# A change to a kernel

A Trainium2 kernel in Tile. Each change is traced through the code before it is run; then its result is given, and at the end why.

## The inputs

From the reference program:

~~~python
D_MODEL = 1024
BATCH = 1
SEQ = 512
DEPTH = 1
N_META = 16
POOL_WIDTH = D_MODEL
POOL_GROUPS = 4
POOL_GROUP_DIM = POOL_WIDTH // POOL_GROUPS
POOL_WINDOWS = (2, 4, 8, 16)
SSM_EXPAND = 2
D_INNER = SSM_EXPAND * D_MODEL
SSM_HEAD_DIM = 64
SSM_HEADS = D_INNER // SSM_HEAD_DIM
SSM_GROUPS = 8
HEADS_PER_GROUP = SSM_HEADS // SSM_GROUPS
D_STATE = 128
CONV_WIDTH = 4
CHUNK = 128
D_XBC = D_INNER + 2 * SSM_GROUPS * D_STATE
D_FF = 4 * D_MODEL
N_BRANCHES = 2
EPS = 1e-5
OFF_POOL = 0
OFF_Z = OFF_POOL + POOL_WIDTH
OFF_XBC = OFF_Z + D_INNER
OFF_DT = OFF_XBC + D_XBC
OFF_GATE = OFF_DT + SSM_HEADS
IN_COLS = OFF_GATE + N_BRANCHES * D_MODEL
kernel_name = "hybrid_pool_ssd_gated_parallel"
_drawn_inputs = setup_inputs
def setup_inputs(seed: int = 0) -> dict:
    key = jax.random.key(seed)
    ks = jax.random.split(key, 24)
    f32 = jnp.float32
    nrm = lambda k, shape, s: jax.random.normal(k, shape, f32) * s
    dt_init = jnp.exp(jax.random.uniform(ks[9], (DEPTH, SSM_HEADS), f32, np.log(1e-3), np.log(1e-1)))
    return {
        "x": nrm(ks[0], (BATCH, SEQ, D_MODEL), 1.0),
        "meta_tokens": nrm(ks[1], (N_META, D_MODEL), 1.0),
        "mix_norm_w": 1.0 + nrm(ks[2], (DEPTH, D_MODEL), 0.02),
        "w_in": nrm(ks[3], (DEPTH, D_MODEL, IN_COLS), D_MODEL ** -0.5),
        "b_gate": nrm(ks[4], (DEPTH, N_BRANCHES * D_MODEL), 0.02),
        "pool_w_group": nrm(ks[5], (DEPTH, POOL_GROUPS, POOL_GROUP_DIM, POOL_GROUP_DIM), POOL_GROUP_DIM ** -0.5),
        "pool_scale": 1.0 + nrm(ks[6], (DEPTH, POOL_WIDTH), 0.02),
        "w_pool_up": nrm(ks[7], (DEPTH, POOL_WIDTH, D_MODEL), POOL_WIDTH ** -0.5),
        "conv_w": nrm(ks[8], (DEPTH, CONV_WIDTH, D_XBC), CONV_WIDTH ** -0.5),
        "conv_b": nrm(ks[10], (DEPTH, D_XBC), 0.02),
        "dt_bias": dt_init + jnp.log(-jnp.expm1(-dt_init)),
        "a_log": jnp.log(jax.random.uniform(ks[11], (DEPTH, SSM_HEADS), f32, 1.0, 16.0)),
        "d_skip": 1.0 + nrm(ks[12], (DEPTH, SSM_HEADS), 0.02),
        "ssd_norm_w": 1.0 + nrm(ks[13], (DEPTH, D_INNER), 0.02),
        "w_ssd_out": nrm(ks[14], (DEPTH, D_INNER, D_MODEL), D_INNER ** -0.5),
        "w_o": nrm(ks[15], (DEPTH, D_MODEL, D_MODEL), D_MODEL ** -0.5),
        "mlp_norm_w": 1.0 + nrm(ks[16], (DEPTH, D_MODEL), 0.02),
        "w_ff1": nrm(ks[17], (DEPTH, D_MODEL, D_FF), D_MODEL ** -0.5),
        "w_ff2": nrm(ks[18], (DEPTH, D_FF, D_MODEL), 0.5 * D_FF ** -0.5),
        "final_norm_w": 1.0 + nrm(ks[19], (D_MODEL,), 0.02),
    }
def setup_inputs(seed=0):
    import zlib
    import numpy as np
    out = dict(_drawn_inputs(seed))
    spreads = {}
    factors = {'mix_norm_w': 3.344,
     'b_gate': 8.0,
     'pool_scale': 6.852,
     'conv_b': 24.968,
     'd_skip': 64.0,
     'ssd_norm_w': 48.392,
     'mlp_norm_w': 16.776,
     'final_norm_w': 8.091}
    for name, (base, spread) in spreads.items():
        noise = np.random.default_rng([zlib.crc32(name.encode()), seed]).standard_normal(out[name].shape)
        drawn = base * np.exp(spread * noise) if base else spread * noise
        out[name] = __import__('jax').numpy.asarray(drawn.astype(out[name].dtype))
    for name, factor in factors.items():
        out[name] = (out[name] * factor).astype(out[name].dtype)
    return out
~~~

## The kernel

This version passes the check below. Parts that the changes do not touch are left out, as marked.

~~~python
from contextlib import ExitStack
import numpy as np
import concourse.bass as bass
from concourse import mybir
from concourse._compat import with_exitstack
from concourse.masks import make_identity
F32 = mybir.dt.float32
F32R = mybir.dt.float32r
AF = mybir.ActivationFunctionType
ALU = mybir.AluOpType
P = 128
D = 1024
SEQ = 512
NM = 16
L = SEQ + NM
HALF = L // 2
NK = D // P
G = 8
R = 4
HEADS = 32
HEAD = 64
DI = 2048
FF = 4096
EPS = 1e-5
WIN = (2, 4, 8, 16)
OFF_Z = 1024
OFF_XBC = 3072
OFF_DT = 7168
OFF_GATE = 7200
V_MIX, V_BG, V_PS, V_CW, V_CB, V_DS, V_SN, V_MN, V_DTB, V_AL = (
# ... lines 31 to 37 stand in the diff
WARM = 9
MQ = 80
@with_exitstack
def kernel_body(ctx: ExitStack, tc, xT, x, w, vec, fnw, out):
    nc = tc.nc
    act, dve, pe, pool = nc.scalar, nc.vector, nc.tensor, nc.gpsimd
    const = ctx.enter_context(tc.tile_pool(name="const", bufs=1, side="left"))
    wp = ctx.enter_context(tc.tile_pool(name="wp", bufs=4, side="left"))
    dram = ctx.enter_context(tc.tile_pool(name="dram", bufs=1, space=bass.MemoryType.DRAM))
    psa = ctx.enter_context(tc.tile_pool(name="psa", bufs=2, space=bass.MemoryType.PSUM))
    psb = ctx.enter_context(tc.tile_pool(name="psb", bufs=4, space=bass.MemoryType.PSUM))
    nblk = [0]
    def block_tiles():
        b = nblk[0]
        nblk[0] += 1
        return (b, wp.tile([P, 1024], F32, tag="raw", name=f"raw{b}", bufs=3),
                wp.tile([P, 1024], F32R, tag="whi", name=f"whi{b}"),
                wp.tile([P, 1024], F32R, tag="wlo", name=f"wlo{b}"))
    def block_part(t, c):
        b, raw, hi, lo = t
        nc.sync.dma_start(raw[:, c], w[b, :, c])
        act.copy(hi[:, c], raw[:, c])
        dve.tensor_tensor(lo[:, c], raw[:, c], hi[:, c].bitcast(F32), op=ALU.subtract)
    ahead = []
    depth = [0]
    def block():
        while len(ahead) <= depth[0]:
            ahead.append(block_tiles())
            block_part(ahead[-1], slice(0, 1024))
        return ahead.pop(0)[2:]
    def units():
        while True:
            hi, lo = block()
            for j in range(NK):
                yield hi[:, j * P : (j + 1) * P], lo[:, j * P : (j + 1) * P]
    def mm3(ps, a, b, first, last):
        (ah, al), (bh, bl) = a, b
        pe.matmul(ps, ah, bh, start=first, stop=False)
        pe.matmul(ps, ah, bl, start=False, stop=False)
        pe.matmul(ps, al, bh, start=False, stop=last)
    ident = const.tile([P, P], F32, name="ident")
    make_identity(nc, ident)
    ones_r = const.tile([P, P], F32R, name="ones_r")
    ones_f = const.tile([P, P], F32, name="ones_f")
    dve.memset(ones_f, 1.0)
    dve.tensor_copy(ones_r, ones_f)
    tri = const.tile([P, P], F32, name="tri")
    pool.affine_select(out=tri, in_=ones_f, compare_op=ALU.is_ge, fill=0.0, base=0,
                       pattern=[[1, P]], channel_multiplier=-1)
    sel = const.tile([P, 2, P], F32, name="sel")
    dve.tensor_copy(sel[:, 0, :], ident[:, P - 1 : P].to_broadcast([P, P]))
    dve.tensor_copy(sel[:, 1, :], ident[:, NM - 1 : NM].to_broadcast([P, P]))
    eps = const.tile([P, 1], F32, name="eps")
    dve.memset(eps, EPS)
    vs = const.tile([P, V_N], F32, name="vs")
    nc.scalar.dma_start(vs, vec)
    def col(off, i, n=P):
        return vs[:n, off + i : off + i + 1]
    dtok = const.tile([P, 2, 4, HEADS], F32, name="dtok")
    dtm = const.tile([NM, 2, HEADS], F32, name="dtm")
    dec = const.tile([P, 4, HEADS], F32, name="dec")
    cdec = const.tile([P, 4, HEADS], F32, name="cdec")
    decm = const.tile([NM, HEADS], F32, name="decm")
    u_stack = ExitStack()
    up = u_stack.enter_context(tc.tile_pool(name="up", bufs=1, side="left"))
    uh = [up.tile([P, 64 + SEQ], F32R, name=f"uh{k}")[:, 64 - NM :] for k in range(NK)]
    ul = [up.tile([P, 64 + SEQ], F32R, name=f"ul{k}")[:, 64 - NM :] for k in range(NK)]
    gc_stack = ExitStack()
    gc = gc_stack.enter_context(tc.tile_pool(name="gc", bufs=2, side="left", reuse_waits="tile"))
    bm = gc.tile([MQ, P], F32R, name="bm", bufs=1)
    xm = gc.tile([MQ, R, HEAD], F32R, name="xm", bufs=1)
    dve.tensor_scalar(bm, ones_f[:MQ], 0.0, None, op0=ALU.mult)
    for i in range(2):
        dve.tensor_scalar(xm[:, 2 * i : 2 * i + 2, :].rearrange("p r d -> p (r d)"), ones_f[:MQ], 0.0, None,
                          op0=ALU.mult)
    m1p = ctx.enter_context(tc.tile_pool(name="m1p", bufs=1, side="right", reuse_waits="tile"))
    m1 = [m1p.tile([P, SEQ], F32, tag=f"m1_{d}", name=f"m1_{d}") for d in range(NK)]
    def psum2(name):
        return psa.tile([P, 1024], F32, tag="mm", name=name)
    def psum1(name):
        return psb.tile([P, 512], F32, tag="s", name=name)
    def proj_step(outs, k, wblk, rhs):
        wh, wl = (t[:, k * P : (k + 1) * P] for t in wblk)
        for o, c in outs:
            pe.matmul(o, wh, rhs[0][k][:, c], start=k == 0, stop=False)
            pe.matmul(o, wh, rhs[1][k][:, c], start=False, stop=False)
        for o, c in outs:
            pe.matmul(o, wl, rhs[0][k][:, c], start=False, stop=k == NK - 1)
    def proj(outs, wblk, rhs):
        for k in range(NK):
            proj_step(outs, k, wblk, rhs)
    def wide(ps, skip=0):
        h = (L - skip) // 2
        runs = [(ps[:, 512 - h : 512], slice(skip, skip + h)),
                (ps[:, 512 : 512 + h], slice(skip + h, L))]
        return runs, ps[:, 512 - h : 512 + h]
    def narrow(ps):
        return [(ps, slice(NM, L))]
    pre_stack = ExitStack()
    pre = pre_stack.enter_context(tc.tile_pool(name="pre", bufs=1, side="right"))
    xt = [pre.tile([P, L], F32, name=f"xt{k}") for k in range(NK)]
    xh = [pre.tile([P, 64 + SEQ], F32R, name=f"xh{k}")[:, 64 - NM :] for k in range(NK)]
    xl = [pre.tile([P, 64 + SEQ], F32R, name=f"xl{k}")[:, 64 - NM :] for k in range(NK)]
    pre.tile([P, 40], F32, name="x_pad")
    rsb = pre.tile([P, L], F32, name="rsb")
    q = pre.tile([P, L], F32, name="q")
    X, U = (xh, xl), (uh, ul)
    H = HEADS
    pdt = [psum1(f"pdt{i}") for i in range(2)]
    dt_runs = [(pdt[0][:, : NM + 256], slice(0, NM + 256)), (pdt[1][:, :256], slice(NM + 256, L))]
    pB = psum2("px0_16")
    runsB, viewB = wide(pB)
    wdt, wB = block_tiles(), block_tiles()
    b, raw, hi, lo = wdt
    nc.sync.dma_start(raw[:, :256], w[b, :, :256])
    spread = lambda t: t.rearrange("p (k c h) -> p k c h", c=4, h=HEADS)
    once = raw[:, :256].rearrange("p (k h) -> p k h", h=HEADS).unsqueeze(2).to_broadcast([P, NK, 4, HEADS])
    for n in range(WARM):
        pe.matmul(pdt[1].rearrange("p (a b) -> p a b", a=4), ones_r,
                  ones_r.unsqueeze(1).to_broadcast([P, 4, P]), start=True, stop=True)
    def x_load(k):
        nc.sync.dma_start(xt[k], xT[:, k, :])
    def x_split(k):
        act.activation(xh[k], xt[k], AF.Copy, scale=col(V_MIX, k))
        dve.scalar_tensor_tensor(xl[k], xt[k], col(V_MIX, k), xh[k].bitcast(F32),
                                 op0=ALU.mult, op1=ALU.subtract)
    x_load(0)
    act.copy(spread(hi)[:, :2], once[:, :2])
    dve.tensor_tensor(spread(lo)[:, :2], once[:, :2], spread(hi)[:, :2].bitcast(F32), op=ALU.subtract)
    x_split(0)
    block_part(wB, slice(0, 256))
    x_load(1)
    proj_step(dt_runs, 0, wdt[2:], X)
    proj_step(runsB, 0, wB[2:], X)
    x_split(1)
    act.copy(spread(hi)[:, 2:], once[:, 2:])
    dve.tensor_tensor(spread(lo)[:, 2:], once[:, 2:], spread(hi)[:, 2:].bitcast(F32), op=ALU.subtract)
    x_load(2)
    block_part(wB, slice(256, 1024))
    proj_step(dt_runs, 1, wdt[2:], X)
    proj_step(runsB, 1, wB[2:], X)
    def square(k):
        if k == 0:
            act.activation(q, xt[k], AF.Square)
        else:
            s = pre.tile([P, L], F32, tag="sq", name=f"sq{k}", bufs=2)
            act.activation(s, xt[k], AF.Square)
            dve.tensor_tensor(q, q, s, op=ALU.add)
    for k in range(2, NK):
# ... lines 187 to 189 left out
        proj_step(dt_runs, k, wdt[2:], X)
        proj_step(runsB, k, wB[2:], X)
        square(k - 2)
    for k in (NK - 2, NK - 1):
        square(k)
    def col_sums(name, qt, n2, tags, bufs=1):
        qh = n2.tile(list(qt.shape), F32R, tag=tags[0], name=f"qh{name}", bufs=bufs)
        ql = n2.tile(list(qt.shape), F32R, tag=tags[1], name=f"ql{name}", bufs=bufs)
        act.copy(qh, qt)
        dve.tensor_tensor(ql, qt, qh.bitcast(F32), op=ALU.subtract)
        return qh, ql
    NT = L // 6
    pn = psum1("pn1")
    for c in range(6):
        pe.matmul(pn[:NT, c : c + 1], q[:, c * NT : (c + 1) * NT], ones_f[:, :1], start=True, stop=True)
    rs = pre.tile([NT, 6], F32, name="rs")
    rsh = pre.tile([NT, 6], F32R, name="rsh")
    rsl = pre.tile([NT, 6], F32R, name="rsl")
    act.activation(rs, pn[:NT, :6], AF.Sqrt, bias=eps[:NT], scale=1.0 / D)
    dve.reciprocal(rs, rs)
    dve.tensor_copy(rsh, rs)
    dve.tensor_tensor(rsl, rs, rsh.bitcast(F32), op=ALU.subtract)
    dg = []
    for t, name in ((rsh, "dgh"), (rsl, "dgl")):
        d = pre.tile([NT, 6, NT], F32R, tag="sq", name=name, bufs=2)
        dve.tensor_tensor(d, ident[:NT, :NT].unsqueeze(1).to_broadcast([NT, 6, NT]),
                          t.bitcast(F32).unsqueeze(2).to_broadcast([NT, 6, NT]), op=ALU.mult)
        dg.append(d)
    for i in range(2):
        pb = psum1(f"pb1_{i}")
        c = slice(3 * i, 3 * i + 3)
        for n in range(2):
            pe.matmul(pb[:, : 3 * NT], ones_r[:NT], dg[n][:, c, :].rearrange("p a b -> p (a b)"),
                      start=n == 0, stop=n == 1)
        act.copy(rsb[:, i * HALF : (i + 1) * HALF], pb[:, :HALF])
    dts = ExitStack()
    dp = dts.enter_context(tc.tile_pool(name="dp", bufs=1, side="right"))
    W = P + NM
# ... lines 228 to 230 left out
    for c in range(4):
        r = slice(c * H, (c + 1) * H)
        src = pdt[0][r, NM + c * P : NM + (c + 1) * P] if c < 2 else pdt[1][r, (c - 2) * P : (c - 1) * P]
        dve.tensor_tensor(v[r, :P], src, rsb[r, NM + c * P : NM + (c + 1) * P], op=ALU.mult)
    dve.tensor_tensor(v[:, P:], pdt[0][:, :NM], rsb[:, :NM], op=ALU.mult)
    act.activation(e, v, AF.Abs, bias=col(V_DTB, 0))
    act.activation(e, e, AF.Exp, scale=-1.0)
    ea = dp.tile([P, 1], F32, name="ea")
    act.activation(ea, col(V_AL, 0), AF.Exp)
    dve.tensor_scalar(s, e, 2.0, None, op0=ALU.add)
# ... lines 241 to 244 left out
    for k in range(6, 0, -1):
        dve.scalar_tensor_tensor(pl, pl, 1.0 / (2 * k + 1), s2, op0=ALU.add, op1=ALU.mult)
    dve.scalar_tensor_tensor(pl, pl, 1.0, s, op0=ALU.add, op1=ALU.mult)
    dve.tensor_scalar(v, v, col(V_DTB, 0), 0.0, op0=ALU.add, op1=ALU.max)
    dve.scalar_tensor_tensor(dt, pl, 2.0, v, op0=ALU.mult, op1=ALU.add)
    dve.tensor_scalar(v, dt, ea, -1.0, op0=ALU.mult, op1=ALU.mult)
    for c in (slice(0, P), slice(P, W)):
        n = c.stop - c.start
        dve.tensor_tensor_scan(acs[:, c], ones_f[:, :n], v[:, c], 0.0, op0=ALU.mult, op1=ALU.add)
    acs_d = dram.tile([H, SEQ], F32, name="acs_d")
    for c in range(4):
        nc.gpsimd.dma_start(acs_d[:, c * P : (c + 1) * P], acs[c * H : (c + 1) * H, :P])
    pt = psum1("pt_dt")
    for j, src in enumerate((dt, acs)):
        pe.transpose(pt[:, j * P : (j + 1) * P], src[:, :P], ident)
        pe.transpose(pt[:NM, 256 + j * H : 256 + (j + 1) * H], src[:H, P:], ident[:H, :H])
    dve.tensor_copy(dtok.rearrange("p a c h -> p (a c h)"), pt[:, :256])
    dve.tensor_copy(dtm.rearrange("p a h -> p (a h)"), pt[:NM, 256 : 256 + 2 * H])
    pq = psum1("pq_dt")
    pe.matmul(pq[:, :128], sel[:, 0, :], dtok[:, 1, :, :].rearrange("p c h -> p (c h)"),
              start=True, stop=True)
    pe.matmul(pq[:NM, 128 : 128 + H], sel[:NM, 1, :NM], dtm[:, 1, :], start=True, stop=True)
    fl = lambda t: t.rearrange("p c h -> p (c h)")
    dve.tensor_tensor(fl(dec), pq[:, :128], fl(dtok[:, 1, :, :]), op=ALU.subtract)
    dve.tensor_tensor(decm, pq[:NM, 128 : 128 + H], dtm[:, 1, :], op=ALU.subtract)
    act.activation(fl(dec), fl(dec), AF.Exp)
    act.activation(decm, decm, AF.Exp)
    act.activation(fl(cdec), pq[:, :128], AF.Exp)
    dve.tensor_tensor(decm, dtm[:, 0, :], decm, op=ALU.mult)
    def norm_u():
        for k in range(NK):
            dve.scalar_tensor_tensor(xt[k], xt[k], col(V_MIX, k), rsb, op0=ALU.mult, op1=ALU.mult)
            act.copy(uh[k], xt[k])
            dve.tensor_tensor(ul[k], xt[k], uh[k].bitcast(F32), op=ALU.subtract)
    def conv(dst, src, ct):
        n = dst.shape[-1]
        e = src.shape[-1] - n
        act.activation(dst, src[:, e:], AF.Identity, bias=col(V_CB, ct), scale=col(V_CW, ct * 4 + 3))
        for j in range(1, 4):
# ... lines 284 to 290 stand in the diff
        ct = gc.tile([P, SEQ], F32, tag="ct", name=f"ct{g}")
        zt = gc.tile([P, 2, SEQ], F32, tag="zt", name=f"zt{g}", bufs=1)
        return xc, bt, ct, zt
    def first_raw(name, ps, skip):
        r = pre.tile([P, L - skip], F32, tag="raw0", name=f"raw0_{name}", bufs=4)
# ... lines 296 to 462 stand in the diff
        if first:
# ... lines 464 to 472 stand in the diff
    dts.close()
    pre_stack.close()
    gs = gc_stack.enter_context(tc.tile_pool(name="gs", bufs=1, side="left", reuse_waits="tile"))
    yp = ctx.enter_context(tc.tile_pool(name="yp", bufs=8, side="right", reuse_waits="tile"))
    acc_stack = ExitStack()
    accp = acc_stack.enter_context(tc.tile_pool(name="accp", bufs=1, side="right", reuse_waits="tile"))
    acc = [accp.tile([P, SEQ], F32, tag=f"acc{d}", name=f"acc{d}") for d in range(NK)]
    ys = []
    def ssd_out(d, ps, ks):
        wh, wl = block()
# ... lines 483 to 512 stand in the diff
    gp_stack = ExitStack()
    gtp = gp_stack.enter_context(tc.tile_pool(name="gtp", bufs=2, side="left", reuse_waits="tile"))
    pool_stack = ExitStack()
    gp = pool_stack.enter_context(tc.tile_pool(name="gp", bufs=2, side="left", reuse_waits="tile"))
    wo_stack = ExitStack()
    wop = wo_stack.enter_context(tc.tile_pool(name="wop", bufs=1, side="right", reuse_waits="tile"))
    yps = {}
    def pool_tile(t):
        win = WIN[t // 2]
        ps = psum2(f"pp{t}")
        skip = min(NM - win, NM - 4)
        runs, view = wide(ps, skip)
        proj(runs, block(), U)
        u = gp.tile([P, L], F32, tag="pu", name=f"pu{t}")
        act.copy(u[:, skip:], view)
        s, wdt, lo_ = u, 1, skip
        while wdt < win:
            o = gp.tile([P, L], F32, tag="pw", name=f"pw{t}_{wdt}")
            lo2 = lo_ + wdt
            dve.tensor_tensor(o[:, lo2:], s[:, lo2:], s[:, lo_ : L - wdt], op=ALU.add)
            s, lo_, wdt = o, lo2, 2 * wdt
        dve.scalar_tensor_tensor(s[:, NM:], s[:, NM:], 1.0 / win, u[:, NM:],
                                 op0=ALU.mult, op1=ALU.subtract)
        ph = gp.tile([P, SEQ], F32R, tag="ph", name=f"ph{t}", bufs=3)
        pl_ = gp.tile([P, SEQ], F32R, tag="pl", name=f"pl{t}", bufs=3)
        act.copy(ph, s[:, NM:])
        dve.tensor_tensor(pl_, s[:, NM:], ph.bitcast(F32), op=ALU.subtract)
        return ph, pl_
    def pool_mix(gi, pooled, wgb):
        ps = [psum1(f"pg{gi}_{j}") for j in range(2)]
        wh, wl = wgb
        for j in range(2):
            for k in range(2):
                o = (gi % 2) * 512 + k * 256 + j * P
                mm3(ps[j], (wh[:, o : o + P], wl[:, o : o + P]), pooled[k], k == 0, k == 1)
        for j in range(2):
            t = 2 * gi + j
            h = yp.tile([P, SEQ], F32R, tag="yh", name=f"yph{t}")
            l = yp.tile([P, SEQ], F32R, tag="yl", name=f"ypl{t}")
            act.activation(h, ps[j], AF.Copy, scale=col(V_PS, t))
            dve.scalar_tensor_tensor(l, ps[j], col(V_PS, t), h.bitcast(F32),
                                     op0=ALU.mult, op1=ALU.subtract)
            yps[t] = (h, l)
    def gate_ssd(d):
        ps = psum1(f"pgs{d}")
        proj(narrow(ps), block(), U)
        gt = gtp.tile([P, SEQ], F32, tag="gt", name=f"gs{d}")
        act.activation(gt, ps, AF.Sigmoid, bias=col(V_BG, NK + d))
        return gt
    pend = [pool_tile(2 * POOL_ORDER[0] + i) for i in range(2)]
    un = units()
    for d in range(NK):
        ps = psum2(f"psl{d}")[:, :SEQ]
        for k in (14, 15):
            mm3(ps, next(un), ys[k], k == 14, k == 15)
        dve.tensor_tensor(acc[d], acc[d], ps, op=ALU.add)
    wgb = block()
    for n, gi in enumerate(POOL_ORDER):
        nxt = []
        if n < 3:
            nxt.append(pool_tile(2 * POOL_ORDER[n + 1]))
        if n == 0:
            gate_pool(NK - 1)
        if n == 3:
            gts = [gate_ssd(MERGE[0])]
        if n == 2:
            wgb = block()
        pool_mix(gi, pend, wgb)
        if n < 3:
            nxt.append(pool_tile(2 * POOL_ORDER[n + 1] + 1))
        pend = nxt
    pool_stack.close()
    mg_stack = ExitStack()
    mgp = mg_stack.enter_context(tc.tile_pool(name="mgp", bufs=1, side="right", reuse_waits="tile"))
    T1, T2 = slice(0, 256), slice(256, 512)
    F = {}
    def halves(names, src, hi, lo, cs):
        act.copy(hi[:, cs], src)
        dve.tensor_tensor(lo[:, cs], src, hi[:, cs].bitcast(F32), op=ALU.subtract)
        for n, name in enumerate(names):
            c = slice(cs.start + 256 * n, cs.start + 256 * (n + 1))
            F[name] = (hi[:, c], lo[:, c])
    a1h = [mgp.tile([P, SEQ], F32R, name=f"a1h{i}") for i in range(2)]
    a1l = mgp.tile([P, SEQ], F32R, name="a1l")
    def factor11(k, lo):
        hi = a1h[k // 2][:, 256 * (k % 2) : 256 * (k % 2) + 256]
        halves([("A11", k)], acc[k][:, T1], hi, lo, T1)
    def lows(k):
        if k == 0:
            return [mgp.tile([P, SEQ], F32R, name=f"l0_{i}") for i in range(3)]
        return [p.tile([P, SEQ], F32R, tag=f"{t}{d}", name=f"l{k}_{t}{d}")
                for p, t in ((m1p, "m1_"), (accp, "acc")) for d in (k - 1, k + 3)]
    def factors(d):
# ... lines 606 to 610 left out
        a1, a2 = acc[k], acc[d]
        s12, s43 = m1[k], m1[d]
        dve.tensor_tensor(s12[:, T1], a1[:, T2], a2[:, T2], op=ALU.subtract)
        dve.tensor_tensor(s12[:, T2], s12[:, T1], a1[:, T1], op=ALU.subtract)
        dve.tensor_tensor(s43[:, T1], a2[:, T1], s12[:, T2], op=ALU.add)
        dve.tensor_tensor(s43[:, T2], a1[:, T1], a1[:, T2], op=ALU.subtract)
# ... lines 617 to 619 left out
        for names, t, name, lo in ((("S1", "S2"), s12, "sa", ls[0]), (("A12", "A22"), a2, "a2", ls[1]),
                                   (("S4", "S3"), s43, "sb", ls[2])):
            hi = mgp.tile([P, SEQ], F32R, name=f"{name}h{k}")
            halves([(n, k) for n in names], t, hi, lo, slice(0, SEQ))
    woq = {}
    def wo_load(name, i, pool=wop):
        b = nblk[0]
        nblk[0] += 1
        t = pool.tile([P, 1024], F32, name=f"wo{name}_{i}")
        nc.sync.dma_start(t, w[b])
        woq[name, i] = t
    def split(src):
        hi = wp.tile([P, 1024], F32R, tag="whi", name=f"shi{nsplit[0]}")
# ... lines 633 to 635 left out
        dve.tensor_tensor(lo, src, hi.bitcast(F32), op=ALU.subtract)
# ... lines 637 to 642 left out
    first = []
# ... lines 644 to 650 left out
        ps = psum2(f"pup{d}")[:, :SEQ]
# ... lines 652 to 655 left out
        dve.tensor_tensor(acc[d], acc[d], gts[n], op=ALU.mult)
        dve.tensor_tensor(m1[d], m1[d], ps, op=ALU.mult)
        dve.tensor_tensor(acc[d], acc[d], m1[d], op=ALU.add)
# ... lines 659 to 672 left out
    vh = [yp.tile([P, SEQ], F32R, tag="yh", name=f"vh{k}") for k in range(NK)]
    vl = [yp.tile([P, SEQ], F32R, tag="yl", name=f"vl{k}") for k in range(NK)]
    def wo_prod(ps, name, wts, start, stop, ts=(0, 1)):
# ... lines 676 to 684 left out
    def onto(T, half, pst, op, t=None):
# ... lines 686 to 698 left out
    def turn(pts, T, half, ts=(0, 1)):
        for kk in range(4):
            k = 4 * half + kk
            for t in ts:
                o = (kk % 2) * 256 + t * P
                pe.transpose(pts[kk // 2][:, o : o + P], ht[:, 2 * T + t, k * P : (k + 1) * P], ident)
# ... lines 705 to 739 left out
    pt = banks("ptA")
# ... lines 741 to 747 left out
    pt = [pp[:, :512], pp[:, 512:]]
# ... lines 749 to 754 left out
    pt = banks("ptC")
# ... lines 756 to 767 left out
        ps, wh, wl = p
# ... lines 769 to 833 left out
    def prod(ps, c, seg, wt, first, last, ts=(0, 1)):
        hh, hl = rel[c]
        wh, wl = wt
        for t in ts:
            for p in range(2):
                st = slice(t * P, (t + 1) * P)
# ... lines 840 to 853 left out
    def squares(t, c, n):
        act.activation(junk[:, : c.stop - c.start], ht[:, t, c], AF.Square, accum_out=fs[:, t, n : n + 1])
    outs = {}
    def finish(t, n):
        rt = fa.tile([P, 2], F32, name=f"rt{t}")
        o = outs[t]
        if n == 3:
            dve.tensor_tensor(fs[:, t, 1:2], fs[:, t, 0:1], fs[:, t, 1:2], op=ADD)
        dve.tensor_scalar(rt[:, 0:1], fs[:, t, n - 2 : n - 1], 1.0 / D, be[:, t : t + 1], op0=ALU.mult, op1=ALU.add)
        act.activation(rt[:, 1:2], fs[:, t, n - 1 : n], AF.Sqrt, bias=rt[:, 0:1], scale=1.0 / D)
        rt = rt[:, 1:2]
        dve.reciprocal(rt, rt)
        act.activation(o[:, :384], o[:, :384], AF.Copy, scale=rt)
        nc.scalar.dma_start(out[t * P : (t + 1) * P, :384], o[:, :384])
        dve.tensor_scalar(o[:, 384:], o[:, 384:], rt, None, op0=ALU.mult)
        nc.sync.dma_start(out[t * P : (t + 1) * P, 384:], o[:, 384:])
    order = [(c, f) for c in range(NC) for f in range(4)]
    for _ in range(6):
# ... lines 872 to 913 left out
    for k, half in ((1, 0), (1, 1), (0, 1), (0, 0)):
        wq[k, half] = split(quarter(f"w{k}{half}_"))
    lastp = psum2("last")
    for t in range(4):
        T, st = t // 2, slice((t % 2) * P, (t % 2 + 1) * P)
        n = 0
        for half in range(2):
# ... lines 921 to 944 left out
def _weight_blocks(i):
# ... lines 946 to 964 left out
    def gate(d):
# ... lines 966 to 1011 left out
        for k, half in ((1, 0), (1, 1), (0, 1), (0, 0)):
# ... lines 1013 to 1017 left out
    for _ in range(6):
# ... lines 1019 to 1021 left out
        for _ in range(3 if c > 4 else 4):
# ... lines 1023 to 1035 left out
def kernel(**inputs):
# ... lines 1037 to 1050 left out
    args = [nc.dram_tensor(n, a.shape, mybir.dt.from_np(a.dtype), kind="ExternalInput").ap()
            for n, a in arrays.items()]
    args.append(nc.dram_tensor("out_dram", (SEQ, D), F32, kind="ExternalOutput").ap())
# ... lines 1054 to 1057 left out
~~~

## The check

Each version is built for the chip and then run in the instruction-level simulator with its race detector on. The run must end, and the outputs must be finite and agree with the reference within bounds. A version can fail by a data race, a semaphore race, a deadlock, NaN or inf, wrong values, a read of memory that it has not written, or a refusal by the build. The simulator fills memory that was never written with NaN and refuses most reads of bytes that still belong to an earlier tile. Tile gives a tile its slot at its first write; tiles of one tag take their slots in the order in which the code first writes them, while other ready work may be reordered; a deadlock over slots is found when the kernel is built. The race detector takes semaphore waits and drains, with what follows from them, as order. Queue order serves between TensorE's matmuls and transposes, except in the row-tile case below; on another engine it does not order a compute instruction's write after an earlier compute instruction's read, whatever the distance. It also counts as data races, when nothing orders them, two engines on one PSUM bank and 32-partition quadrant, reads included; two matmuls from different row tiles of one tiling mode into one bank and quadrant; and two Pool instructions in which different Q7 cores both read or both write the same 16 partitions, the cores being counted from each operand's start partition. A wait on an engine's compute instruction covers its earlier compute instructions. Most reads of SBUF or PSUM bytes last written under another tensor's name are refused, padding included.

## Change 1, to the kernel above

~~~diff
--- before.py
+++ after.py
@@ -31,7 +31,7 @@
     0, 8, 24, 32, 160, 192, 208, 224, 232, 233)
 V_N = 234
 GATES_FIRST = 3
-GATE_AT = {1: 3, 2: 4, 3: 5, 5: 6}
+GATE_AT = {1: 3, 2: 4, 3: 5, 6: 6}
 POOL_ORDER = (3, 2, 1, 0)
 MERGE = (0, 4, 1, 5, 2, 6, 3, 7)
 WO_ORDER = [(q, i) for q in ("b11", "b12", "b22") for i in range(2)]
@@ -284,7 +284,8 @@
             o = max(0, j - e)
             dve.scalar_tensor_tensor(dst[:, o:], src[:, e + o - j : e + n - j],
                                      col(V_CW, ct * 4 + 3 - j), dst[:, o:], op0=ALU.mult, op1=ALU.add)
-        act.activation(dst, dst, AF.Silu)
+    def silu(t):
+        act.activation(t, t, AF.Silu)
     def group_tiles(g):
         xc = gc.tile([P, 2, L], F32, tag="xc", name=f"xc{g}")
         bt = gc.tile([P, L], F32, tag="bt", name=f"bt{g}")
@@ -296,167 +297,162 @@
         act.copy(r, ps)
         dve.tensor_tensor(r, r, rsb[:, skip:], op=ALU.mult)
         return r
-    def group_proj(g, cur, gate=None):
-        first = g == 0
+    def tiles_of(g, cur):
         xc, bt, ct, zt = cur
-        for dst, t, skip in ((bt, 16 + g, 0), (ct, 24 + g, NM - 4), (xc[:, 0, :], 2 * g, 0),
-                             (xc[:, 1, :], 2 * g + 1, 0)):
-            if first and dst is bt:
+        return ((bt, 16 + g, 0), (ct, 24 + g, NM - 4), (xc[:, 0, :], 2 * g, 0), (xc[:, 1, :], 2 * g + 1, 0))
+    def first_group(cur):
+        zt = cur[3]
+        for dst, t, skip in tiles_of(0, cur):
+            if t == 16:
                 view = viewB
             else:
-                runs, view = wide(psum2(f"px{g}_{t}"), skip)
-                proj(runs, block(), X if first else U)
-            conv(dst, first_raw(t, view, skip) if first else view, t)
-            yield
-        if gate is not None:
-            gate_pool(gate)
-            yield
-        ps = psum2(f"pz{g}")
+                runs, view = wide(psum2(f"px0_{t}"), skip)
+                proj(runs, block(), X)
+            conv(dst, first_raw(t, view, skip), t)
+            silu(dst)
+        ps = psum2("pz0")
         for i in range(2):
-            proj(narrow(ps[:, i * SEQ : (i + 1) * SEQ]), block(), X if first else U)
-            if gate is None and i == 0:
-                yield
-        zf = zt.rearrange("p i t -> p (i t)")
-        if first:
-            dve.tensor_tensor(zt, ps.rearrange("p (i t) -> p i t", i=2),
-                              rsb[:, NM:].unsqueeze(1).to_broadcast([P, 2, SEQ]), op=ALU.mult)
-            act.activation(zf, zf, AF.Silu)
-        else:
-            act.activation(zf, ps, AF.Silu)
-        yield
+            proj(narrow(ps[:, i * SEQ : (i + 1) * SEQ]), block(), X)
+        dve.tensor_tensor(zt, ps.rearrange("p (i t) -> p i t", i=2),
+                          rsb[:, NM:].unsqueeze(1).to_broadcast([P, 2, SEQ]), op=ALU.mult)
+        silu(zt.rearrange("p i t -> p (i t)"))
+    def xbc_tile(g, cur, n):
+        dst, t, skip = tiles_of(g, cur)[n]
+        runs, view = wide(psum2(f"px{g}_{t}"), skip)
+        proj(runs, block(), U)
+        return lambda: conv(dst, view, t)
+    def z_half(ps, i):
+        proj(narrow(ps[:, i * SEQ : (i + 1) * SEQ]), block(), U)
     def bc(ap, n):
         return ap.unsqueeze(len(ap.shape)).to_broadcast(list(ap.shape) + [n])
-    def ssd(g, cur):
-        xc, bt, ct, zt = cur
-        hs = slice(R * g, R * g + R)
-        tok = lambda c: slice(NM + c * P, NM + (c + 1) * P)
-        ctok = lambda c: slice(c * P, (c + 1) * P)
-        flat = lambda t: t.rearrange("p r d -> p (r d)")
-        abc = gs.tile([P, R, SEQ], F32, tag="abc", name=f"abc{g}")
-        nc.gpsimd.dma_start(abc, acs_d[hs, :].partition_broadcast(P))
-        xdt = gs.tile([P, 4, R, 64], F32, tag="xdt", name=f"xdt{g}")
-        xdm = gs.tile([NM, R, 64], F32, tag="xdm", name=f"xdm{g}")
-        btok = gs.tile([P, 3, P], F32, tag="btok", name=f"btok{g}")
-        ptb = psum1(f"ptb{g}")
-        for c in range(3):
-            pe.transpose(ptb[:, c * P : (c + 1) * P], bt[:, tok(c)], ident)
-        pe.transpose(ptb[:NM, 3 * P :], bt[:, :NM], ident)
-        act.copy(btok.rearrange("p c n -> p (c n)"), ptb[:, : 3 * P])
-        hi, mid, low = slice(0, NM), slice(32, 32 + NM), slice(64, 64 + NM)
-        pbm = ptb[:NM, 3 * P :]
-        act.copy(bm[hi], pbm)
-        act.copy(bm[mid], pbm)
-        dve.tensor_tensor(bm[low], pbm, bm[hi].bitcast(F32), op=ALU.subtract)
-        pm = psum1(f"ptm{g}")
-        for i in range(2):
-            pe.transpose(pm[:NM, i * P : (i + 1) * P], xc[:, i, :NM], ident)
-        dve.tensor_tensor(xdm, pm[:NM, :256].rearrange("p (r d) -> p r d", r=R),
-                          bc(decm[:, hs], 64), op=ALU.mult)
-        dve.tensor_copy(xm[hi], xdm)
-        dve.tensor_copy(xm[low], xdm)
-        dve.tensor_tensor(xm[mid], xdm, xm[hi].bitcast(F32), op=ALU.subtract)
-        for b in range(2):
-            pt = psum1(f"ptx{g}_{b}")
-            for c in range(2):
-                for i in range(2):
-                    o = c * 256 + i * P
-                    pe.transpose(pt[:, o : o + P], xc[:, i, tok(2 * b + c)], ident)
-            dve.tensor_tensor(xdt[:, 2 * b : 2 * b + 2, :, :],
-                              pt.rearrange("p (c r d) -> p c r d", c=2, r=R),
-                              bc(dtok[:, 0, 2 * b : 2 * b + 2, hs], 64), op=ALU.mult)
-        xdd = gs.tile([P, 3, R, 64], F32, tag="xdd", name=f"xdd{g}")
-        dve.tensor_tensor(xdd, xdt[:, :3, :, :], bc(dec[:, :3, hs], 64), op=ALU.mult)
-        eb = gs.tile([P, 2, SEQ], F32, tag="eb", name=f"eb{g}")
-        ap = abc.rearrange("p (i j) l -> p i j l", j=2)
-        for j in range(2):
-            js = slice(64 * j, 64 * j + 64)
-            act.activation(eb[js, :, :], ap[js, :, j, :], AF.Exp)
-        dm = abc.rearrange("p r (c l) -> p r c l", c=4)
-        for r in range(R):
+    class Scan:
+        def __init__(self, g, cur):
+            self.g, self.cur = g, cur
+            self.hs = slice(R * g, R * g + R)
+            self.abc = gs.tile([P, R, SEQ], F32, tag="abc", name=f"abc{g}")
+            nc.gpsimd.dma_start(self.abc, acs_d[self.hs, :].partition_broadcast(P))
+            self.dm = self.abc.rearrange("p r (c l) -> p r c l", c=4)
+        def turn(self):
+            g, hs = self.g, self.hs
+            xc, bt, ct, zt = self.cur
+            self.xdt = xdt = gs.tile([P, 4, R, 64], F32, tag="xdt", name=f"xdt{g}")
+            xdm = gs.tile([NM, R, 64], F32, tag="xdm", name=f"xdm{g}")
+            self.btok = gs.tile([P, 3, P], F32, tag="btok", name=f"btok{g}")
+            ptb = psum1(f"ptb{g}")
+            for c in range(3):
+                pe.transpose(ptb[:, c * P : (c + 1) * P], bt[:, tok(c)], ident)
+            pe.transpose(ptb[:NM, 3 * P :], bt[:, :NM], ident)
+            hi, mid, low = slice(0, NM), slice(32, 32 + NM), slice(64, 64 + NM)
+            pbm = ptb[:NM, 3 * P :]
+            act.copy(bm[hi], pbm)
+            act.copy(bm[mid], pbm)
+            act.copy(self.btok.rearrange("p c n -> p (c n)"), ptb[:, : 3 * P])
+            dve.tensor_tensor(bm[low], pbm, bm[hi].bitcast(F32), op=ALU.subtract)
+            pm = psum1(f"ptm{g}")
+            for i in range(2):
+                pe.transpose(pm[:NM, i * P : (i + 1) * P], xc[:, i, :NM], ident)
+            dve.tensor_tensor(xdm, pm[:NM, :256].rearrange("p (r d) -> p r d", r=R),
+                              bc(decm[:, hs], 64), op=ALU.mult)
+            dve.tensor_copy(xm[hi], xdm)
+            dve.tensor_copy(xm[low], xdm)
+            dve.tensor_tensor(xm[mid], xdm, xm[hi].bitcast(F32), op=ALU.subtract)
+            for b in range(2):
+                pt = psum1(f"ptx{g}_{b}")
+                for c in range(2):
+                    for i in range(2):
+                        o = c * 256 + i * P
+                        pe.transpose(pt[:, o : o + P], xc[:, i, tok(2 * b + c)], ident)
+                dve.tensor_tensor(xdt[:, 2 * b : 2 * b + 2, :, :],
+                                  pt.rearrange("p (c r d) -> p c r d", c=2, r=R),
+                                  bc(dtok[:, 0, 2 * b : 2 * b + 2, hs], 64), op=ALU.mult)
+            self.xdd = gs.tile([P, 3, R, 64], F32, tag="xdd", name=f"xdd{g}")
+            dve.tensor_tensor(self.xdd, xdt[:, :3, :, :], bc(dec[:, :3, hs], 64), op=ALU.mult)
+        def spread(self):
+            self.eb = gs.tile([P, 2, SEQ], F32, tag="eb", name=f"eb{self.g}")
+            ap = self.abc.rearrange("p (i j) l -> p i j l", j=2)
+            for j in range(2):
+                js = slice(64 * j, 64 * j + 64)
+                act.activation(self.eb[js, :, :], ap[js, :, j, :], AF.Exp)
+        def spans(self, rs):
+            for r in rs:
+                for c in range(4):
+                    h = R * self.g + r
+                    act.activation(self.dm[:, r, c, :], self.dm[:, r, c, :], AF.Relu, scale=-1.0,
+                                   bias=dtok[:, 1, c, h : h + 1])
+        def decays(self, i):
+            d = self.abc[:, 2 * i : 2 * i + 2]
+            act.activation(d, d, AF.Exp, scale=-1.0)
+        def states(self):
+            g, hs, btok, xdd = self.g, self.hs, self.btok, self.xdd
+            xc, bt, ct, zt = self.cur
+            pc = psum1(f"pcb{g}")
             for c in range(4):
-                if r < 2:
-                    act.activation(dm[:, r, c, :], dm[:, r, c, :], AF.Relu, scale=-1.0,
-                                   bias=dtok[:, 1, c, R * g + r : R * g + r + 1])
-                else:
-                    dve.tensor_scalar(dm[:, r, c, :], dm[:, r, c, :], dtok[:, 1, c, R * g + r : R * g + r + 1],
-                                      0.0, op0=ALU.subtract, op1=ALU.min)
-        act.activation(abc[:, :2], abc[:, :2], AF.Exp, scale=-1.0)
-        act.activation(abc[:, 2:], abc[:, 2:], AF.Exp)
-        yield
-        pc = psum1(f"pcb{g}")
-        for c in range(4):
-            pe.matmul(pc[:, c * P : (c + 1) * P], bt[:, tok(c)], ct[:, ctok(c)], start=True, stop=True)
-        cbm = gs.tile([P, 4, P], F32, tag="cbm", name=f"cbm{g}")
-        dve.tensor_tensor(cbm, pc.rearrange("p (c l) -> p c l", c=4),
-                          tri.unsqueeze(1).to_broadcast([P, 4, P]), op=ALU.mult)
-        st = [gs.tile([P, R, 64], F32, tag=f"st{c}", name=f"st{c}_{g}") for c in range(4)]
-        pss = [psum1(f"pst{g}_{b}") for b in range(2)]
-        pv = [pss[c // 2][:, (c % 2) * 256 : (c % 2) * 256 + 256] for c in range(4)]
-        pe.matmul(pv[0], bm, flat(xm), start=True, stop=True)
-        for c in range(3):
-            pe.matmul(pv[c + 1], btok[:, c, :], xdd[:, c, :, :].rearrange("p r d -> p (r d)"),
-                      start=True, stop=True)
-        act.copy(flat(st[0]), pv[0])
-        for c in range(3):
-            dve.tensor_tensor(st[c + 1], st[c], bc(cdec[:, c, hs], 64), op=ALU.mult)
-            dve.tensor_tensor(flat(st[c + 1]), flat(st[c + 1]), pv[c + 1], op=ALU.add)
-        dve.tensor_tensor(dm, dm, cbm.unsqueeze(1).to_broadcast([P, R, 4, P]), op=ALU.mult)
-        yield
-        yield
-        yt = gs.tile([P, 2, SEQ], F32, tag="yt", name=f"yt{g}")
-        po = [psum1(f"po{g}_{i}") for i in range(2)]
-        py = [psum1(f"py{g}_{i}") for i in range(2)]
-        for i in range(2):
-            for c in range(4):
-                pe.matmul(po[i][:, c * P : (c + 1) * P],
-                          flat(st[c])[:, i * P : (i + 1) * P], ct[:, ctok(c)], start=True, stop=True)
-        for i in range(2):
-            for c in range(4):
-                for j in range(2):
-                    r = 2 * i + j
-                    pe.matmul(py[i][64 * j : 64 * j + 64, c * P : (c + 1) * P],
-                              xdt[:, c, r, :], dm[:, r, c, :], start=True, stop=True)
-        for i in range(2):
-            y = yt[:, i, :]
-            dve.tensor_tensor(y, po[i], eb[:, i, :], op=ALU.mult)
-            dve.tensor_tensor(y, y, py[i], op=ALU.add)
-            dve.scalar_tensor_tensor(y, xc[:, i, NM:], col(V_DS, 2 * g + i), y,
-                                     op0=ALU.mult, op1=ALU.add)
+                pe.matmul(pc[:, c * P : (c + 1) * P], bt[:, tok(c)], ct[:, ctok(c)], start=True, stop=True)
+            self.cbm = gs.tile([P, 4, P], F32, tag="cbm", name=f"cbm{g}")
+            dve.tensor_tensor(self.cbm, pc.rearrange("p (c l) -> p c l", c=4),
+                              tri.unsqueeze(1).to_broadcast([P, 4, P]), op=ALU.mult)
+            self.st = st = [gs.tile([P, R, 64], F32, tag=f"st{c}", name=f"st{c}_{g}") for c in range(4)]
+            pss = [psum1(f"pst{g}_{b}") for b in range(2)]
+            pv = [pss[c // 2][:, (c % 2) * 256 : (c % 2) * 256 + 256] for c in range(4)]
+            pe.matmul(pv[0], bm, flat(xm), start=True, stop=True)
+            for c in range(3):
+                pe.matmul(pv[c + 1], btok[:, c, :], xdd[:, c, :, :].rearrange("p r d -> p (r d)"),
+                          start=True, stop=True)
+            act.copy(flat(st[0]), pv[0])
+            for c in range(3):
+                dve.tensor_tensor(st[c + 1], st[c], bc(cdec[:, c, hs], 64), op=ALU.mult)
+                dve.tensor_tensor(flat(st[c + 1]), flat(st[c + 1]), pv[c + 1], op=ALU.add)
+        def scores(self, i):
+            d = self.abc[:, 2 * i : 2 * i + 2, :]
+            dve.tensor_tensor(d, d, self.cbm.rearrange("p c l -> p (c l)").unsqueeze(1)
+                              .to_broadcast([P, 2, SEQ]), op=ALU.mult)
+        def outputs(self):
+            g, st, ct = self.g, self.st, self.cur[2]
+            self.yt = gs.tile([P, 2, SEQ], F32, tag="yt", name=f"yt{g}")
+            self.po = [psum1(f"po{g}_{i}") for i in range(2)]
+            self.py = [psum1(f"py{g}_{i}") for i in range(2)]
+            for i in range(2):
+                for c in range(4):
+                    pe.matmul(self.po[i][:, c * P : (c + 1) * P],
+                              flat(st[c])[:, i * P : (i + 1) * P], ct[:, ctok(c)], start=True, stop=True)
+            for i in range(2):
+                for c in range(4):
+                    for j in range(2):
+                        r = 2 * i + j
+                        pe.matmul(self.py[i][64 * j : 64 * j + 64, c * P : (c + 1) * P],
+                                  self.xdt[:, c, r, :], self.dm[:, r, c, :], start=True, stop=True)
+        def gather(self, i):
+            xc, zt = self.cur[0], self.cur[3]
+            y = self.yt[:, i, :]
+            dve.tensor_tensor(y, self.po[i], self.eb[:, i, :], op=ALU.mult)
+            dve.tensor_tensor(y, y, self.py[i], op=ALU.add)
+            dve.scalar_tensor_tensor(y, xc[:, i, NM:], col(V_DS, 2 * self.g + i), y, op0=ALU.mult, op1=ALU.add)
             dve.tensor_tensor(y, y, zt[:, i, :], op=ALU.mult)
-            if i == 0:
-                yield
-        sq = gs.tile([P, 2, SEQ], F32, tag="eb", name=f"sqg{g}")
-        act.activation(sq, yt, AF.Square)
-        dve.tensor_tensor(sq[:, 0, :], sq[:, 0, :], sq[:, 1, :], op=ALU.add)
-        qh, ql = col_sums(f"g{g}", sq[:, 0, :], gs, ("qh", "ql"))
-        yield
-        pn = psum1(f"png{g}")
-        pe.matmul(pn, ones_r, qh, start=True, stop=False)
-        pe.matmul(pn, ones_r, ql, start=False, stop=True)
-        rs = gs.tile([P, SEQ], F32, tag="cbm", name=f"rs{g}")
-        act.activation(rs, pn, AF.Ln, bias=eps, scale=1.0 / 256)
-        act.activation(rs, rs, AF.Exp, scale=-0.5)
-        yield
-        for i in range(2):
-            y = yt[:, i, :]
-            dve.scalar_tensor_tensor(y, y, col(V_SN, 2 * g + i), rs, op0=ALU.mult, op1=ALU.mult)
-            yh = yp.tile([P, SEQ], F32R, tag="yh", name=f"yh{g}_{i}")
-            yl = yp.tile([P, SEQ], F32R, tag="yl", name=f"yl{g}_{i}")
-            act.copy(yh, y)
-            dve.tensor_tensor(yl, y, yh.bitcast(F32), op=ALU.subtract)
-            ys.append((yh, yl))
-        yield
-    def weave(a, b, counts):
-        end = object()
-        for _, n in zip(a, counts):
-            while n and b:
-                if next(b[0], end) is end:
-                    b.pop(0)
-                else:
-                    n -= 1
-        for rest in [a] + b:
-            for _ in rest:
-                pass
+        def squares(self):
+            sq = gs.tile([P, 2, SEQ], F32, tag="eb", name=f"sqg{self.g}")
+            act.activation(sq, self.yt, AF.Square)
+            dve.tensor_tensor(sq[:, 0, :], sq[:, 0, :], sq[:, 1, :], op=ALU.add)
+            self.q = col_sums(f"g{self.g}", sq[:, 0, :], gs, ("qh", "ql"))
+        def norm(self):
+            self.pn = psum1(f"png{self.g}")
+            for n in range(2):
+                pe.matmul(self.pn, ones_r, self.q[n], start=n == 0, stop=n == 1)
+        def root(self):
+            self.rs = gs.tile([P, SEQ], F32, tag="cbm", name=f"rs{self.g}")
+            act.activation(self.rs, self.pn, AF.Ln, bias=eps, scale=1.0 / 256)
+            act.activation(self.rs, self.rs, AF.Exp, scale=-0.5)
+        def finish(self):
+            for i in range(2):
+                y = self.yt[:, i, :]
+                dve.scalar_tensor_tensor(y, y, col(V_SN, 2 * self.g + i), self.rs, op0=ALU.mult, op1=ALU.mult)
+                yh = yp.tile([P, SEQ], F32R, tag="yh", name=f"yh{self.g}_{i}")
+                yl = yp.tile([P, SEQ], F32R, tag="yl", name=f"yl{self.g}_{i}")
+                act.copy(yh, y)
+                dve.tensor_tensor(yl, y, yh.bitcast(F32), op=ALU.subtract)
+                ys.append((yh, yl))
+    tok = lambda c: slice(NM + c * P, NM + (c + 1) * P)
+    ctok = lambda c: slice(c * P, (c + 1) * P)
+    flat = lambda t: t.rearrange("p r d -> p (r d)")
     def gate_pool(d, first=False):
         ps = psum2(f"pgp{d}")[:, :SEQ]
         proj(narrow(ps), block(), X if first else U)
@@ -464,9 +460,7 @@
             dve.tensor_tensor(m1[d], ps, rsb[:, NM:], op=ALU.mult)
         act.activation(m1[d], m1[d] if first else ps, AF.Sigmoid, bias=col(V_BG, d))
     cur = group_tiles(0)
-    gp0 = group_proj(0, cur)
-    for _ in gp0:
-        pass
+    first_group(cur)
     for d in range(GATES_FIRST):
         gate_pool(d, True)
     norm_u()
@@ -483,30 +477,113 @@
         for n, k in enumerate(ks):
             c = slice(n * P, (n + 1) * P)
             mm3(ps, (wh[:, c], wl[:, c]), ys[k], n == 0, n == len(ks) - 1)
-    def out_half():
-        for dd in range(4):
-            ps = psum2(f"pso{dd}")
-            for i in range(2):
-                ssd_out(2 * dd + i, ps[:, i * SEQ : (i + 1) * SEQ], range(8))
-                act.copy(acc[2 * dd + i], ps[:, i * SEQ : (i + 1) * SEQ])
-                yield
-    def out_part():
-        un = units()
-        for d in range(NK):
-            ps = psum2(f"psp{d}")[:, :SEQ]
-            for k in range(8, 14):
-                mm3(ps, next(un), ys[k], k == 8, k == 13)
-            dve.tensor_tensor(acc[d], acc[d], ps, op=ALU.add)
-            yield
-    STEPS = {3: (1, 1, 1, 1, 1, 1, 0), 4: (2, 2, 2, 2, 2, 4, 0), 7: (2, 2, 0, 2, 1, 1, 0)}
+    half = {}
+    def out_half(d):
+        if d % 2 == 0:
+            half[0] = psum2(f"pso{d}")
+        ps = half[0][:, (d % 2) * SEQ : (d % 2 + 1) * SEQ]
+        ssd_out(d, ps, range(8))
+        act.copy(acc[d], ps)
+    part = units()
+    def out_part(d):
+        ps = psum2(f"psp{d}")[:, :SEQ]
+        for k in range(8, 14):
+            mm3(ps, next(part), ys[k], k == 8, k == 13)
+        dve.tensor_tensor(acc[d], acc[d], ps, op=ALU.add)
     depth[0] = 2
-    with tc.manual_schedule(engines={mybir.EngineType.PE}):
+    late = None
+    with tc.manual_schedule(engines={mybir.EngineType.PE, mybir.EngineType.Activation, mybir.EngineType.DVE}):
         for g in range(G):
-            nxt = group_tiles(g + 1) if g + 1 < G else None
-            fill = [group_proj(g + 1, nxt, GATE_AT.get(g))] if nxt else [out_part()]
-            if g == 4:
-                fill = [out_half()] + fill
-            weave(ssd(g, cur), fill, STEPS.get(g, (1, 1, 1, 1, 2, 0, 0)))
+            sc = Scan(g, cur)
+            last = g + 1 == G
+            if not last:
+                nxt = group_tiles(g + 1)
+                tile_ = lambda n: xbc_tile(g + 1, nxt, n)
+            sc.turn()
+            if last or g == 4:
+                step = out_part if last else out_half
+                sc.spread()
+                step(0)
+                sc.spans((0, 1))
+                sc.states()
+                step(1)
+                sc.decays(0)
+                sc.spans((2,))
+                step(2)
+                sc.spans((3,))
+                sc.decays(1)
+                sc.scores(0)
+                sc.scores(1)
+                sc.outputs()
+                step(3)
+                sc.gather(0)
+                step(4)
+                sc.gather(1)
+                sc.squares()
+                step(5)
+                step(6)
+                sc.norm()
+                step(7)
+                sc.root()
+                sc.finish()
+                if last:
+                    break
+                convs = tile_(0)
+                convs()
+                tile_(1)()
+                tile_(2)()
+                tile_(3)()
+            else:
+                after = tile_(0)
+                if late is not None:
+                    late.root()
+                    late.finish()
+                    late = None
+                sc.spread()
+                after()
+                sc.states()
+                after = tile_(1)
+                sc.spans((0, 1))
+                sc.decays(0)
+                sc.spans((2,))
+                after()
+                after = tile_(2)
+                sc.spans((3,))
+                sc.decays(1)
+                sc.scores(0)
+                sc.scores(1)
+                after()
+                sc.outputs()
+                after = tile_(3)
+                sc.gather(0)
+                sc.gather(1)
+                after()
+            gate = GATE_AT.get(g)
+            xc, bt, ct, zt = nxt
+            silus = lambda: [silu(t) for t in (bt, ct, xc.rearrange("p i t -> p (i t)"))]
+            ps = None
+            if gate is not None:
+                pg = psum2(f"pgp{gate}")[:, :SEQ]
+                proj(narrow(pg), block(), U)
+                sc.squares()
+                sc.norm()
+                ps = psum2(f"pz{g + 1}")
+                z_half(ps, 0)
+                sc.root()
+                sc.finish()
+                act.activation(m1[gate], pg, AF.Sigmoid, bias=col(V_BG, gate))
+                silus()
+            else:
+                ps = psum2(f"pz{g + 1}")
+                z_half(ps, 0)
+                if g != 4:
+                    sc.squares()
+                    late = sc
+                silus()
+                if g != 4:
+                    sc.norm()
+            z_half(ps, 1)
+            act.activation(zt.rearrange("p i t -> p (i t)"), ps, AF.Silu)
             cur = nxt
     depth[0] = 0
     gc_stack.close()
~~~

### Trace

1. Hunks in the diff's order:
 - `GATE_AT` moves gate 6 from g=5 to g=6.
 - `conv` loses its final Silu; `silu(t)` is new.
 - `group_proj` becomes `first_group`, `xbc_tile` and `z_half` (psa tag "mm", gc tiles).
 - `ssd` becomes class `Scan` (gs tags abc, xdt, xdm, btok, xdd, eb, cbm, st, yt, qh, ql; psb tag "s"; bm, xm; ys).
 - Heads 2 and 3 move from the DVE min form to the ACT Relu form.
 - `out_half` and `out_part` become per-d functions.
 - `weave` becomes a written order, with PE, Activation and DVE under `manual_schedule`.

2. Weight blocks. Does consumption order still match the host's? The old normal group took bt, ct, x0, x1, the gate if any, then z0, z1. The new one takes `tile_(0..3)`, then `pg`, then `z_half` 0 and 1: the same. At g=4 the old weave exhausted `out_half` (8 blocks) before `group_proj`; the new code runs step 0..7 and then `tile_(0)`. At g=7 it is 48 units, which is six blocks of 8. Only the gate-6 block moves, from g=5 to g=6. The host order in `_weight_blocks` is left out, so whether it follows `GATE_AT` cannot be read; nothing printed contradicts it.

3. Silu. After `conv` is stripped, is every tile activated before it is read? Group 0 has `silu(dst)` for each tile. Later groups run `silus()` over bt, ct and all of xc (2*528 columns, skip 0) in both branches, after the fourth conv. `turn(g+1)` comes at the next trip. zt gets Silu from `ps` after both `z_half` calls have filled 1024 columns. Every element is activated once.

4. Decay algebra. `spans` makes relu(acs_s - acs_l), and `decays` makes exp of its negative, which equals exp(min(acs_l - acs_s, 0)), the old value for heads 2 and 3. The bias index `h = R*g + r` is right. The in-place order matters: `spread` reads abc before the first `spans` in both branches. `decays(0)` follows spans (0,1), `decays(1)` follows 2 and 3, and `scores` follows both `decays` and `states`, which writes cbm. The cbm view of 512 columns matches abc's (c l) layout.

5. Late norm. With no gate, `late = sc` and its root runs in the next trip; is it ever lost or too late? g=0: late, finished in g=1. Gates stand at 1, 2, 3, so ys holds 8 entries before g=4. g=4 finishes itself and `g != 4` skips a second squares. g=5: late, finished in g=6's normal branch. g=6 has a gate and finishes in its own trip, so ys holds 14 entries before g=7's `out_part(0)` reads 8..13. g=7 finishes before the break. The `GATE_AT` move is what makes this hold.

6. psb, 4 slots. png0 is written at the end of g=0, then `turn(1)` writes ptb, ptm, ptx_0, ptx_1, while png0 is read only by `late.root()`. Could the fifth tile stick? The earlier ptb and ptm are released by reads that come before it in program order, so a free slot appears. Even if it needed png0's slot, PE would wait for ACT's Ln. Before that Ln, ACT has the ptb copies and one weight split; the split's whi slot belongs to block n-2, a z half multiplied before the turn. Neither waits for ptx_1. In `states` 3 tiles are live; `outputs` takes po0, po1, py0, py1, all 4, and by then png, pc and pst have had their readers emitted. No cycle.

7. psa, 2 slots. Each `after()` stands before the next `tile_`, so one px is live. In the gate branch pg and pz are both live, two slots, px3 having been read by its conv. Silu of pz precedes the next px. At g=4 one pso serves d and d+1, and its copies precede d+2. It fits.

8. gs tags with one buffer:
 - eb1 is first written in `spread`, after sqg0's two readers in `col_sums`; sqg follows both gathers' reads of eb.
 - The "cbm" tag runs cbm0, rs0 (`late.root`), cbm1 (`states`, after `late.finish`).
 - yt1 is first written by `gather(0)` of g=1, after `late.finish` read yt0.
 - qh and ql are read by `norm` in the same trip.
 - abc{g+1} is filled by a gpsimd DMA after `outputs(g)` used it.
 Every last use comes earlier in the code, so in-order ACT, DVE and PE cannot wait on their own future.

9. gc and yp. bt{g+1} takes bt{g-1}'s slot, last read in `states(g-1)`; ct by `outputs`, xc by `gather`. zt has one buffer, and gather(0) and (1) precede its rewrite. yh and yl have 8: ys[8] is written by `finish(4)` after step(7) read ys[0..7]. Entries 8..15 then fill exactly 8.

10. Weight slots. Depth rises from 0 to 2, so the first block() stages n, n+1, n+2 in 4 whi and 3 raw buffers. Steady state: block n stages n+2, needing whi of n-2 and raw of n-1, both consumed earlier. `units` asks for block b+1 only after the 8 products of b. At the exit two staged blocks remain and depth 0 pops them. No wait points forward.

11. Operands and races. `gather` has one PSUM input per DVE instruction. The py products use the same column halves, with K=128 and no row tiles. GpSimd touches only the SBUF abc. The idle rows of bm and xm (16..31, 48..63) stay zero from the initial multiplies; each turn writes 0..15, 32..47 and 64..79. The pso halves are different banks, so ACT reads one while PE fills the other; the Trainium skill's PSUM page gives different banks as clean. Same-engine write-after-read still comes under the automatic dependency waits; the manual block fixes order only and removes none in the printed lines.

12. Names. Methods resolve `gs`, `tok`, `ctok`, `flat` at call time, and all are bound before g=0. `half` is rebound as a loop variable only later, after `out_half`'s last call. pz0 against pz1.., and pgp3..6 against pgp7, do not clash. No tile grows, so a space sum is not needed.

13. Weighing: the riskiest new access is png0 held across `turn(1)`'s four PSUM tiles on three in-order engines. It is closed by `late.root()` depending only on work emitted before it, with ptb and ptm already read. The left-out host ordering for gate 6 is the remaining doubt, and would show as wrong values. The forecast is a pass.

Verdict before the run: it passes the check (chance of passing: 87 in 100).

### Result

The version passed the check.

## Why change 1 passed

A near version produced NaN or inf:

~~~text
NonfiniteError: dt.float32@abc0_824_set:[[2048, 128], [1, 128]]_acted has 4829 nonfinite elements, 29.473876953125%
~~~

From that version to this one (the hunks that bear on the fault; 2 others are left out):

~~~diff
--- before.py
+++ after.py
@@ -273,5 +272,4 @@
     act.activation(fl(cdec), pq[:, :128], AF.Exp)
     dve.tensor_tensor(decm, dtm[:, 0, :], decm, op=ALU.mult)
-    dve.tensor_scalar(fl(nacs), fl(dtok[:, 1, :, :]), -1.0, None, op0=ALU.mult)
     def norm_u():
         for k in range(NK):
@@ -376,9 +374,13 @@
                 js = slice(64 * j, 64 * j + 64)
                 act.activation(self.eb[js, :, :], ap[js, :, j, :], AF.Exp)
-        def decays(self, rs):
+        def spans(self, rs):
             for r in rs:
                 for c in range(4):
-                    a = self.dm[:, r, c, :]
-                    act.activation(a, a, AF.Exp, bias=nacs[:, c, R * self.g + r : R * self.g + r + 1])
+                    h = R * self.g + r
+                    act.activation(self.dm[:, r, c, :], self.dm[:, r, c, :], AF.Relu, scale=-1.0,
+                                   bias=dtok[:, 1, c, h : h + 1])
+        def decays(self, i):
+            d = self.abc[:, 2 * i : 2 * i + 2]
+            act.activation(d, d, AF.Exp, scale=-1.0)
         def states(self):
             g, hs, btok, xdd = self.g, self.hs, self.btok, self.xdd
@@ -403,6 +405,6 @@
         def scores(self, i):
             d = self.abc[:, 2 * i : 2 * i + 2, :]
-            dve.scalar_tensor_tensor(d, d, 1.0, self.cbm.rearrange("p c l -> p (c l)").unsqueeze(1)
-                                     .to_broadcast([P, 2, SEQ]), op0=ALU.min, op1=ALU.mult)
+            dve.tensor_tensor(d, d, self.cbm.rearrange("p c l -> p (c l)").unsqueeze(1)
+                              .to_broadcast([P, 2, SEQ]), op=ALU.mult)
         def outputs(self):
             g, st, ct = self.g, self.st, self.cur[2]
@@ -536,13 +540,15 @@
                     late.finish()
                     late = None
-                sc.decays((0,))
+                sc.spread()
                 after()
                 sc.states()
                 after = tile_(1)
-                sc.decays((1, 2))
+                sc.spans((0, 1))
+                sc.decays(0)
+                sc.spans((2,))
                 after()
                 after = tile_(2)
-                sc.decays((3,))
-                sc.spread()
+                sc.spans((3,))
+                sc.decays(1)
                 sc.scores(0)
                 sc.scores(1)
~~~

The easiest place to break was the in-place decay on `abc`. `acs` is a running sum of negative terms (`dt * ea * -1`), so for l before s the difference acs_l - acs_s is positive and can be large.

The passing code clamps before the exponential. `spans` writes `AF.Relu, scale=-1.0, bias=dtok[:, 1, c, h : h + 1]`, which is relu(acs_s - acs_l). Then `decays` takes `AF.Exp, scale=-1.0`, so every value is at most 1. `tri` later zeroes the unwanted triangle.

The near version ran `act.activation(a, a, AF.Exp, bias=nacs...)` on the raw difference and put `ALU.min` with 1.0 only in `scores`. A min would bring inf back to 1, but the check refuses inf on the way. Its message names `abc0`, `_acted`, with 128 by 128 elements. 4829 of 16384 is the printed 29.47%, under the about half of a block that lies on the unwanted side. The pair is likely the per-head, per-chunk Exp of group 0; the message names the tensor, not the line.

Its order also put `sc.spread()` after all `decays`, so `eb` would have been an exponential of already exponentiated values (not run that far). The passing version calls `spread` before the first `spans`. That exp(positive difference) can overflow follows from the code; the refusal comes from the message and the stated check.

On a chip. No chip run of this version is shown, and a pass in the simulator leaves that open.

The trace in hindsight. The forecast was right. Step 4 decided it: it derived relu then exp of the negative, and found that `spread` reads `abc` before the first `spans`. It treated this as algebra and never said that the clamp keeps the exponential finite, which is the risk the near run shows. Its last step named png0's PSUM slot as the riskiest access instead. Step 2 rested on the left-out `_weight_blocks` for the gate-6 block; the pass settles that the host order follows. The pass also settles the slot order doubts of steps 6 to 10 for the build and the simulator.

To carry over. When a masked exponential is rewritten, check that the clamp stands before the Exp and not after it, since inf on the way fails even if a later min or mask would remove it; and check that other readers of an in-place tile come before the first overwrite.
